# A change to a kernel

A Trainium2 kernel in Tile. Each change is traced through the code before it is run; then its result is given, and at the end why.

## The inputs

From the reference program:

~~~python
D_MODEL = 4096
BATCH = 1
SEQ = 256
DEPTH = 1
MIX_W = D_MODEL
HEAD_DIM = 128
ATTN_W = MIX_W // 2
CONV_W = MIX_W - ATTN_W
N_ATTN_HEADS = ATTN_W // HEAD_DIM
N_CONV_GROUPS = CONV_W // HEAD_DIM
BLOCK = 256
TOPK = 3
QCHUNK = 32
CONV_WIDTH = 3
NUM_BUCKETS = 32
MAX_DISTANCE = 128
EPS = 1e-6
PROJ_W = 4 * ATTN_W + 4 * CONV_W
kernel_name = "hymba_moba_shortconv_t5bias"
_drawn_inputs = setup_inputs
def setup_inputs(seed: int = 0) -> dict:
    key = jax.random.key(seed)
    ks = jax.random.split(key, 8)
    x = jax.random.normal(ks[0], (BATCH, SEQ, D_MODEL), jnp.float32)
    norm_gain = 1.0 + 0.02 * jax.random.normal(ks[1], (DEPTH, D_MODEL), jnp.float32)
    w_in = jax.random.normal(ks[2], (DEPTH, D_MODEL, PROJ_W), jnp.float32) * D_MODEL ** -0.5
    conv_w = jax.random.normal(ks[3], (DEPTH, CONV_WIDTH, CONV_W), jnp.float32) * CONV_WIDTH ** -0.5
    w_out = jax.random.normal(ks[4], (DEPTH, ATTN_W + CONV_W, D_MODEL), jnp.float32) * (ATTN_W + CONV_W) ** -0.5
    rel_bias = 0.5 * jax.random.normal(ks[5], (NUM_BUCKETS, N_ATTN_HEADS), jnp.float32)
    final_gain = 1.0 + 0.02 * jax.random.normal(ks[6], (D_MODEL,), jnp.float32)
    return {"x": x, "norm_gain": norm_gain, "w_in": w_in, "conv_w": conv_w,
            "w_out": w_out, "rel_bias": rel_bias, "final_gain": final_gain}
def setup_inputs(seed=0):
    import zlib
    import numpy as np
    out = dict(_drawn_inputs(seed))
    spreads = {}
    factors = {'norm_gain': 3.477, 'final_gain': 7.926, 'rel_bias': 5.913}
    for name, (base, spread) in spreads.items():
        noise = np.random.default_rng([zlib.crc32(name.encode()), seed]).standard_normal(out[name].shape)
        drawn = base * np.exp(spread * noise) if base else spread * noise
        out[name] = jnp.asarray(drawn.astype(out[name].dtype))
    for name, factor in factors.items():
        out[name] = (out[name] * factor).astype(out[name].dtype)
    return out
~~~

## The kernel

This version passes the check below.

~~~python
from contextlib import ExitStack
import numpy as np
import concourse.bass as bass
import concourse.tile as tile
from concourse import mybir
from concourse._compat import with_exitstack
from concourse.masks import make_identity
F32 = mybir.dt.float32
F32R = mybir.dt.float32r
BF16 = mybir.dt.bfloat16
AF = mybir.ActivationFunctionType
ALU = mybir.AluOpType
AX = mybir.AxisListType
P = 128
S = 256
D = 4096
KT = D // P
NQ = KT // 2
H = 16
HG = 4
NDP = 4
EPS = 1e-6
SCALE = 128 ** -0.5
MASKED = -1e30
B = 512
QUAD = 4 * B
WARM = 12
AHEAD = 2
RING = 3
SLOT = 4
LO = 4
HI = 2
LEAD = 2
KEPT = 13
BUCKETS = 32
COPIES = 32
EDGES = [16, 19, 21, 24, 27, 31, 35, 40, 46, 52, 59, 67, 77, 87, 99, 113]
SEVEN = frozenset((0, 2, 4, 6, 8, 10, 12))
FIRST = (1, 3, 5, 7, 0, 9, 2, 11, 4, 8, 6, 10, 13, 12, 14, 15)
USUAL = (0, 1, 2, 3, 4, 5, 6, 7, 8, 9, 10, 11, 12, 13, 14, 15)
N_PAIRS = 16
PAIRS = [x for g in range(4) for x in (((0, 1), g), ((2, 3), g))]
PAIRS += [x for g in range(4) for x in (((4, 6), g), ((7, 5), g))]
ORDERS = [FIRST] + [USUAL] * (N_PAIRS - 1) + [FIRST] + [USUAL] * (NDP - 1)
SEVENS = [SEVEN] * (N_PAIRS + NDP)
SEVENS[0] = SEVENS[N_PAIRS] = SEVEN - {0, 2, 4, 6}
SEVENS[1] = SEVEN - {0, 2}
RAISE = {(1, 1): 4, (1, 3): 6, (1, 12): 0, (1, 14): 2,
         (N_PAIRS, 6): 0, (N_PAIRS, 8): 2, (N_PAIRS, 10): 4, (N_PAIRS, 12): 6}
M_AT = {(15, 3): 1, (15, 5): 3, (15, 7): 5, (15, 8): 7, (15, 9): 0, (15, 10): 9, (15, 11): 2,
        (15, 13): 11, (15, 14): 4, (15, 15): 8, (16, 0): 6, (16, 2): 10, (16, 3): 13, (16, 5): 12,
        (16, 7): 14, (16, 9): 15}
@with_exitstack
def hymba_layer(ctx: ExitStack, tc: tile.TileContext, xT, xres, gain, w, convw, wout,
                relb, onehot, fgain, out):
    nc = tc.nc
    PSUM = bass.MemoryType.PSUM
    ps_ = ctx.enter_context(tc.tile_pool(name="ps", bufs=1, space=PSUM))
    dram = ctx.enter_context(tc.tile_pool(name="dram", bufs=1, space=bass.MemoryType.DRAM))
    const = ctx.enter_context(tc.tile_pool(name="const", bufs=1, side="left"))
    g_sb = const.tile([P, KT], F32, name="g_sb")
    ident = const.tile([P, P], F32, name="ident")
    make_identity(nc, ident)
    rT = const.tile([P, 2], F32, name="rT")
    rQ = const.tile([P, 2], F32, name="rQ")
    cw = const.tile([P, 16, 3], F32, name="cw")
    sx = const.tile([P, 2, NDP], F32, name="sx")
    ss = const.tile([P, 2, 2 * NDP], F32, name="ss")
    const.tile([P, 8], F32, name="pad")
    bias_d = dram.tile([H, COPIES, 384], F32, name="bias_d")
    m_d = dram.tile([NQ, P, 4 * P], F32, name="m_d")
    kt = ctx.enter_context(tc.tile_pool(name="kt", bufs=1, side="left"))
    wp = ctx.enter_context(tc.tile_pool(name="wp", bufs=1, side="left"))
    ep = ctx.enter_context(tc.tile_pool(name="ep", bufs=1, side="left"))
    right = ExitStack()
    pool = right.enter_context(tc.tile_pool(name="attn", bufs=1, side="right"))
    cur = {"pool": pool}
    def bank(n):
        return ps_.tile([P, 512], F32, name=f"p{n}")
    zero = pool.tile([P, 512], BF16, name="zero", tag="qk", bufs=2)
    nc.vector.memset(zero, 0.0)
    warm = bank(1)
    for _ in range(WARM):
        nc.tensor.matmul(warm, zero[:, :P], zero, start=True, stop=True)
    spare = const.tile([P, 2], F32, name="spare")
    nc.scalar.copy(spare, zero[:, :2])
    A = {}
    def operands(q):
        A[q] = kt.tile([P, 7 if q in SEVEN else 4, 2, P], F32R, name=f"k{q}")
        return A[q]
    def sums_of(c):
        for dst, a, b, op in ((4, 0, 2, ALU.subtract), (5, 4, 1, ALU.subtract),
                              (6, 3, 5, ALU.add), (0, 1, 0, ALU.subtract)):
            nc.vector.tensor_tensor(c[:, dst], c[:, a], c[:, b], op)
    def parts(dst, c):
        nc.scalar.copy(dst[:, :, 0], c)
        nc.vector.tensor_tensor(dst[:, :, 1], c, dst[:, :, 0].bitcast(F32), ALU.subtract)
    def x_load(q):
        xr = pool.tile([P, 2, S], F32, name="xr", tag="pt", bufs=4)
        nc.sync.dma_start(xr, xT[q].rearrange("p (k t) -> p k t", k=2))
        return xr
    def x_scaled(q, xr):
        c = ep.tile([P, 8, P], F32, name="c", bufs=2)
        for j in range(2):
            nc.scalar.activation(c[:, 2 * j:2 * j + 2], xr[:, j].rearrange("p (a b) -> p a b", a=2),
                                 AF.Copy, scale=g_sb[:, 2 * q + j:2 * q + j + 1])
        return c
    def x_parts(q, xr):
        dst = operands(q)
        if q in SEVENS[0]:
            c = x_scaled(q, xr)
            sums_of(c)
            parts(dst, c[:, :7])
            return
        for j in range(2):
            d, xk = dst[:, 2 * j:2 * j + 2], xr[:, j].rearrange("p (a b) -> p a b", a=2)
            g = g_sb[:, 2 * q + j:2 * q + j + 1]
            nc.scalar.activation(d[:, :, 0], xk, AF.Copy, scale=g)
            nc.vector.scalar_tensor_tensor(d[:, :, 1], xk, g, d[:, :, 0].bitcast(F32),
                                           op0=ALU.mult, op1=ALU.subtract)
    def m_load(q):
        c = ep.tile([P, 8, P], F32, name="c", bufs=2)
        nc.sync.dma_start(c[:, :4], m_d[q].rearrange("p (a b) -> p a b", a=4))
        return c
    def m_parts(q, c):
        dst = operands(q)
        if q in SEVENS[N_PAIRS]:
            sums_of(c)
            parts(dst, c[:, :7])
        else:
            parts(dst[:, :4], c[:, :4])
    def made_up(q, c):
        sums_of(c)
        parts(A[q][:, 4:7], c[:, 4:7])
        parts(A[q][:, :1], c[:, :1])
    def squares(n):
        p, t = divmod(n, 2)
        xq = pool.tile([P, 2, B], F32, name="xq", tag="qk"[t]).rearrange("p n c -> p (n c)")
        nc.sync.dma_start(xq, xres[p][:, t * 2 * B:(t + 1) * 2 * B])
        nc.scalar.activation(xq, xq, AF.Square, accum_out=sx[:, t, p:p + 1])
    def rsqrt(dst, ps, n):
        v = const.tile([P, n], F32, name="rs_v", tag=f"rs_v{n}")
        s = const.tile([P, n], F32, name="rs_s", tag=f"rs_s{n}")
        nc.vector.tensor_scalar(v, ps, 1.0 / D, EPS, op0=ALU.mult, op1=ALU.add)
        nc.scalar.activation(s, v, AF.Sqrt)
        nc.vector.reciprocal(dst, s)
        nc.vector.tensor_tensor(s, dst, dst, ALU.mult)
        nc.vector.tensor_tensor(s, s, v, ALU.mult)
        nc.vector.tensor_scalar(s, s, -0.5, 1.5, op0=ALU.mult, op1=ALU.add)
        nc.vector.tensor_tensor(dst, dst, s, ALU.mult)
    def token_scale():
        s2 = const.tile([P, 2], F32, name="s2x")
        nc.vector.tensor_reduce(s2, sx, axis=AX.X, op=ALU.add)
        rsqrt(rT, s2, 2)
        nc.vector.tensor_scalar(rQ, rT, SCALE, None, op0=ALU.mult)
    def r_(t):
        return rT[:, t:t + 1]
    def bias_rows():
        tab = pool.tile([BUCKETS + 1, H], F32, name="tab", tag="lg", bufs=2)
        nc.vector.memset(tab, MASKED)
        nc.sync.dma_start(tab[:BUCKETS], relb)
        oh = pool.tile([BUCKETS + 1, 384], F32, name="oh", tag="bt", bufs=2)
        nc.sync.dma_start(oh, onehot)
        ps = bank(5)
        nc.tensor.matmul(ps[:H, :384], tab, oh, start=True, stop=True)
        row = pool.tile([H, 384], F32, name="row", tag="lg", bufs=2)
        nc.vector.tensor_copy(row, ps[:H, :384])
        return row
    def bias_store(row):
        nc.sync.dma_start(bias_d, row[:, None, :].to_broadcast([H, COPIES, 384]))
    V, Z, Q, K, QK, SM, PT, AM, BT, MT = [{} for _ in range(10)]
    def bias_load(h):
        if h >= H:
            return
        bt = BT[h] = pool.tile([P, 384], F32, name="bt", bufs=2)
        base = bias_d.offset + h * COPIES * 384
        for a in range(0, P, COPIES):
            for c0, c1, at in ((0, S, P - 1), (S, 384, S - 1)):
                nc.sync.dma_start(bt[a:a + COPIES, c0:c1],
                                  bass.AP(tensor=bias_d.tensor, offset=base + at - a,
                                          ap=[[383, COPIES], [1, c1 - c0]]))
    def turn(h, n):
        g, c = h // HG, (h % HG) * P
        ps = bank(n)
        for i, src in enumerate((Q, K)):
            for t in range(2):
                nc.tensor.transpose(ps[:, i * S + t * P:i * S + (t + 1) * P], src[g][:, t, c:c + P], ident)
        QK[h] = pool.tile([P, 512], F32, name="qk", bufs=2)
        nc.scalar.copy(QK[h], ps)
    def scores(h, n):
        qk, bt = QK.pop(h), BT.pop(h)
        ps = bank(n)
        nc.tensor.matmul(ps[:, :S], qk[:, P:S], qk[:, S:], start=True, stop=True)
        nc.tensor.matmul(ps[:, S:384], qk[:, :P], qk[:, S:384], start=True, stop=True)
        lg = pool.tile([P, 384], F32, name="lg", bufs=2)
        nc.vector.tensor_tensor(lg, ps[:, :384], bt, ALU.add)
        bias_load(h + 2)
        st = pool.tile([P, 6], F32, name="st", bufs=5)
        for i, (a, b) in enumerate(((0, S), (S, 384))):
            nc.vector.tensor_reduce(st[:, i:i + 1], lg[:, a:b], axis=AX.X, op=ALU.max, negate=True)
            nc.scalar.activation(lg[:, a:b], lg[:, a:b], AF.Exp, bias=st[:, i:i + 1],
                                 accum_out=st[:, 2 + i:3 + i])
        nc.vector.reciprocal(st[:, 4:6], st[:, 2:4])
        SM[h] = lg, st
    def probs(h, n):
        ps = bank(n)
        lg, st = SM[h]
        for j in range(3):
            nc.tensor.transpose(ps[:, j * P:(j + 1) * P], lg[:, j * P:(j + 1) * P], ident)
        PT[h] = pool.tile([P, 2 * S], F32, name="pt", bufs=4)[:, :384]
        nc.scalar.copy(PT[h], ps[:, :384])
    def values(h, n):
        g, c = h // HG, (h % HG) * P
        v, pt = V[g][:, :, c:c + P], PT.pop(h)
        st = SM.pop(h)[1]
        ps = bank(n)
        nc.tensor.matmul(ps[:, :P], pt[:, S:], v[:, 0], start=True, stop=True)
        nc.tensor.matmul(ps[:, P:S], pt[:, :P], v[:, 0], start=True, stop=False)
        nc.tensor.matmul(ps[:, P:S], pt[:, P:S], v[:, 1], start=False, stop=True)
        AM[h] = pool.tile([P, 2, P], F32, name="am", bufs=2)
        for t in range(2):
            nc.vector.scalar_tensor_tensor(AM[h][:, t], ps[:, t * P:(t + 1) * P], st[:, 5 - t:6 - t],
                                           Z[g][:, t, c:c + P], op0=ALU.mult, op1=ALU.mult)
    def m_tile(k):
        if k % 2 == 0:
            if k < H:
                t = ep.tile([P, 8, P], F32, name="c", bufs=2)[:, :4].rearrange("p (k a) c -> p k (a c)", k=2)
            else:
                t = cur["pool"].tile([P, 2, S], F32, name="mt", bufs=2)
            MT[k // 2] = t
        return MT[k // 2][:, k % 2]
    def m_store(k):
        if k % 2:
            nc.sync.dma_start(m_d[k // 2], MT.pop(k // 2).rearrange("p k t -> p (k t)"))
    def mixed(h, n):
        am = AM.pop(h)
        ps = bank(n)
        for t in range(2):
            nc.tensor.transpose(ps[:, t * P:(t + 1) * P], am[:, t], ident)
        nc.scalar.copy(m_tile(h), ps[:, :S])
        m_store(h)
    cv = {}
    right2 = ExitStack()
    def open_conv():
        right.close()
        cur["pool"] = right2.enter_context(tc.tile_pool(name="conv", bufs=1, side="right"))
        nc.sync.dma_start(cw, convw)
    def conv(k, n):
        j = (k % 4) * P
        s, b = cv["s"][:, :, j:j + P], cv["b"][:, :, j:j + P]
        ps = bank(n)
        for t in range(2):
            nc.tensor.transpose(ps[:, t * P:(t + 1) * P], s[:, t], ident)
        for t in range(2):
            nc.tensor.transpose(ps[:, S + t * P:S + (t + 1) * P], b[:, t], ident)
        y = cur["pool"].tile([P, S], F32, name="y", bufs=2)
        nc.scalar.activation(y, ps[:, :S], AF.Copy, scale=cw[:, k, 2:3])
        for i in (1, 2):
            nc.vector.scalar_tensor_tensor(y[:, i:], ps[:, :S - i], cw[:, k, 2 - i:3 - i], y[:, i:],
                                           op0=ALU.mult, op1=ALU.add)
        nc.vector.tensor_tensor(m_tile(16 + k), ps[:, S:], y, ALU.mult)
        m_store(16 + k)
    ENDS = ((3, 1, 1, "v"), (2, 1, 0, "e"), (4, 0, 0, "u"), (8, 0, 1, "w"))
    def early(acc):
        e, v, u, w_ = (ep.tile([P, B], F32, name=f"e{i}") for i in range(4))
        nc.scalar.copy(e, acc[1])
        nc.vector.tensor_tensor(v, acc[6], e, ALU.add)
        nc.vector.tensor_tensor(u, acc[7], v, ALU.add)
        nc.vector.tensor_tensor(v, acc[5], v, ALU.subtract)
        nc.vector.tensor_tensor(w_, acc[5], u, ALU.subtract)
        return {"e": e, "v": v, "u": u, "w": w_}
    def scaled(es, rows):
        for _, t, n, name in ENDS:
            nc.scalar.activation(es[name], es[name], AF.Copy, scale=rows[n][:, t:t + 1])
    def scaled(e, r):
        nc.scalar.activation(e, e, AF.Copy, scale=r)
    def two_done(dsts, rows):
        acc, es = cur["acc"], cur["es"]
        for b_, t, n, name in ENDS:
            nc.vector.scalar_tensor_tensor(dsts[n][:, t], acc[b_], rows[n][:, t:t + 1], es[name],
                                           op0=ALU.mult, op1=ALU.add)
    def qk_end(g):
        Q[g], K[g] = (pool.tile([P, 2, B], F32, name=x) for x in "qk")
        two_done((Q[g], K[g]), (rQ, rT))
    def vz_end(g):
        V[g], Z[g] = (pool.tile([P, 2, B], F32, name=x, tag=y) for x, y in ("vq", "zk"))
        two_done((V[g], Z[g]), (rT, rT))
        nc.scalar.activation(Z[g], Z[g], AF.Silu)
    def hc_end(g):
        if g == 0:
            open_conv()
        h, s = cur["pool"].tile([P, 2, B], F32, name="ch", tag="hz"), cur["pool"].tile([P, 2, B], F32, name="s")
        cv["s"] = s
        two_done((h, s), (rT, rT))
        nc.vector.tensor_tensor(s, s, h, ALU.mult)
    def zb_end(g):
        z, b = cur["pool"].tile([P, 2, B], F32, name="cz", tag="hz"), cur["pool"].tile([P, 2, B], F32, name="b")
        cv["b"] = b
        two_done((z, b), (rT, rT))
        nc.scalar.activation(z, z, AF.Silu)
        nc.vector.tensor_tensor(b, b, z, ALU.mult)
    fin = {}
    def open_out():
        right2.close()
        fin["pool"] = ctx.enter_context(tc.tile_pool(name="fin", bufs=1, side="right"))
        fin["hg"] = fin["pool"].tile([P, 2, D], F32, name="hg")
        out_load(0)
    def out_load(p):
        nc.sync.dma_start(fin["hg"][:, :, 2 * p * B:2 * (p + 1) * B], xres[p].rearrange("p (t f) -> p t f", t=2))
    def gain_load(p):
        gf = fin["gf"] = ep.tile([P, 8, P], F32, name="c", bufs=2).rearrange("p n c -> p (n c)")
        nc.sync.dma_start(gf, bass.AP(tensor=fgain.tensor, offset=fgain.offset + p * 2 * B,
                                      ap=[[0, P], [1, 2 * B]]))
    def row_of(p, t, n):
        c = 2 * p + n
        return fin["hg"][:, t, c * B:(c + 1) * B]
    def out_early(p, acc):
        v, u = (ep.tile([P, B], F32, name=f"e{i}") for i in range(2))
        x11, x12, x21, x22 = row_of(p, 1, 0), row_of(p, 1, 1), row_of(p, 0, 0), row_of(p, 0, 1)
        nc.scalar.copy(v, acc[1])
        nc.vector.tensor_tensor(x11, x11, v, ALU.add)
        nc.vector.tensor_tensor(v, acc[6], v, ALU.add)
        nc.vector.tensor_tensor(u, acc[7], v, ALU.add)
        nc.vector.tensor_tensor(v, acc[5], v, ALU.subtract)
        nc.vector.tensor_tensor(x12, x12, v, ALU.add)
        nc.vector.tensor_tensor(x21, x21, u, ALU.add)
        nc.vector.tensor_tensor(u, acc[5], u, ALU.subtract)
        nc.vector.tensor_tensor(x22, x22, u, ALU.add)
        gain_load(p)
    def out_end(p, ts=(1, 0), accs=(2, 3, 4, 8)):
        for b_, t, n, _ in ENDS:
            if t not in ts or b_ not in accs:
                continue
            hh = row_of(p, t, n)
            nc.vector.tensor_tensor(hh, cur["acc"][b_], hh, ALU.add)
            sq = ep.tile([P, B], F32, name=f"e{2 + n}")
            nc.scalar.activation(sq, hh, AF.Square, accum_out=ss[:, t, 2 * p + n:2 * p + n + 1])
            nc.vector.tensor_tensor(hh, hh, fin["gf"][:, n * B:(n + 1) * B], ALU.mult)
    def finish(t):
        s2 = const.tile([P, 1], F32, name="s2", bufs=2)
        nc.vector.tensor_reduce(s2, ss[:, t], axis=AX.X, op=ALU.add)
        rf = const.tile([P, 1], F32, name="rf", bufs=2)
        rsqrt(rf, s2, 1)
        for n, (a, b) in enumerate(((0, 512), (512, 1024), (1024, 2048), (2048, 3072), (3072, 4096))):
            row = fin["hg"][:, t, a:b]
            if n == 2:
                nc.scalar.activation(row, row, AF.Copy, scale=rf)
            else:
                nc.vector.tensor_scalar(row, row, rf, None, op0=ALU.mult)
            nc.sync.dma_start(out[t * P:(t + 1) * P, a:b], row)
    quads = [(p, i, q) for p, order in enumerate(ORDERS) for i, q in enumerate(order)]
    raws, xrs, halves, sums, kept_at = {}, {}, {}, {}, []
    def load(n):
        if n >= len(quads):
            return
        p, i, q = quads[n]
        raw = raws[n] = wp.tile([P, QUAD], F32, name="raw", bufs=AHEAD + 1)
        src = w[n] if n < w.shape[0] else wout[n - w.shape[0]]
        if p == 0:
            if i == 0:
                nc.scalar.dma_start(g_sb, gain)
                xr = xrs[q] = pool.tile([P, 2, S], F32, name="xr", tag="pt", bufs=4)
                for j, engine in enumerate((nc.sync, nc.scalar)):
                    engine.dma_start(xr[:, j], xT[q][:, j * S:(j + 1) * S])
            else:
                xrs[q] = x_load(q)
        if n < LEAD:
            for j in range(4):
                nc.sync.dma_start(raw[:, j * B:(j + 1) * B], src[:, j * B:(j + 1) * B])
        else:
            nc.sync.dma_start(raw, src)
    def units_of(n):
        p, i, q = quads[n]
        if q in SEVENS[p]:
            return [(n, "raw", 1, (((1, 1),), ((6, 3),), ((3, 2),))),
                    (n, "sum", 0, (((4, 5),), ((0, 7),))),
                    (n, "sum", 2, (((5, 6),), ((2, 4),)))]
        a, b = (((1, 3), (0, 8)), ((1, 2), (0, 4))), (((3, 3), (2, 8)), ((3, 2), (2, 4)))
        if n < LEAD or p == N_PAIRS + NDP - 1 and i >= KEPT:
            return [(n, "raw", 0, a), (n, "raw", 2, b)]
        return [(n, "raw", 0, a + b)]
    units = [u for n in range(len(quads)) for u in units_of(n)]
    def split(u):
        n, kind, at, products = units[u]
        first = u == 0 or units[u - 1][0] != n
        p, i, q = quads[n]
        if first:
            load(n + AHEAD)
            if p == 0:
                x_parts(q, xrs.pop(q))
            if q in SEVENS[p]:
                raw = raws[n].rearrange("p (b c) -> p b c", b=4)
                t = sums[n] = wp.tile([P, 4, B], F32, name="sum")
                nc.vector.tensor_tensor(t[:, :2], raw[:, 1:3], raw[:, :1].to_broadcast([P, 2, B]), ALU.add)
                nc.vector.tensor_tensor(t[:, 2], t[:, 0], raw[:, 2], ALU.add)
                nc.vector.tensor_tensor(t[:, 3], t[:, 2], raw[:, 3], ALU.add)
        src = raws[n] if kind == "raw" else sums[n].rearrange("p b c -> p (b c)")
        m = len(products) * B
        src = src[:, at * B:at * B + m]
        if p == N_PAIRS + NDP - 1 and i >= KEPT:
            spot = USUAL[2 * len(kept_at):]
            kept_at.append(u)
            hi, lo = (kt.tile([P, 7 if k in SEVEN else 4, 2, P], F32R, name=f"k{k}")
                      .rearrange("p n h c -> p (n h c)") for k in spot[:2])
        else:
            hi = wp.tile([P, SLOT * B], F32R, name="hi", bufs=RING)
            lo = wp.tile([P, SLOT * B], F32R, name="lo", bufs=RING)
        step = B if n < LEAD else min(m, LO * B)
        for a in range(0, m, step):
            half = step if step < 2 * HI * B else HI * B
            for b in range(a, a + step, half):
                nc.scalar.copy(hi[:, b:b + half], src[:, b:b + half])
            c = slice(a, a + step)
            nc.vector.tensor_tensor(lo[:, c], src[:, c], hi[:, c].bitcast(F32), ALU.subtract)
        halves[u] = hi, lo
    def tasks_of(p):
        t = {}
        def put(at, f, *a):
            t.setdefault(at, []).append((f, a))
        if p < 8 and p % 2:
            for j, (at, banks) in enumerate(zip(((4, 7, 14), (6, 10, 17), (9, 13, 20), (12, 16, 23)),
                                                ((1, 7, 5), (6, 1, 6), (5, 7, 7), (6, 1, 5)))):
                for f, a_, n in zip((turn, scores, probs), at, banks):
                    put(a_, f, p // 2 * HG + j, n)
        elif 2 <= p <= 8:
            for j, (at, banks) in enumerate(zip(((4, 8), (8, 12), (12, 16), (16, 20)),
                                                ((1, 7), (6, 5), (1, 7), (6, 5)))):
                for f, a_, n in zip((values, mixed), at, banks):
                    put(a_, f, (p - 2) // 2 * HG + j, n)
        elif p == N_PAIRS + 1:
            put(8, nc.scalar.activation, spare[:, :1], ss[:, 0, :1], AF.Sqrt)
        elif p in (10, 12, 14):
            for j in range(4):
                put(4 + 5 * j, conv, (p - 10) // 2 * 4 + j, (1, 6, 7, 5)[j])
        return t
    ENDERS = ([x for g in range(4) for x in ((qk_end, g), (vz_end, g))]
              + [x for g in range(4) for x in ((hc_end, g), (zb_end, g))])
    m_order = list(M_AT.values())
    m_raw = {}
    acc = {}
    for n in range(AHEAD):
        load(n)
    split(0)
    split(1)
    last_seven = [max(i for i, q in enumerate(o) if q in SEVENS[p]) for p, o in enumerate(ORDERS)]
    plan = {}
    for u, (n, kind, at, products) in enumerate(units):
        for pr in products:
            for a_, b_ in pr:
                plan.setdefault((quads[n][0], b_), []).append((u, a_))
    first_of = {pb: x[0] for pb, x in plan.items()}
    last_of = {pb: x[-1] for pb, x in plan.items()}
    def block(u, hi, lo, b0, a_, b_):
        p, i, q = quads[units[u][0]]
        h_, l_ = hi[:, b0 * B:(b0 + 1) * B], lo[:, b0 * B:(b0 + 1) * B]
        s0, s1 = first_of[p, b_] == (u, a_), last_of[p, b_] == (u, a_)
        if s0:
            acc[b_] = bank(b_)
        a, b = A[q][:, a_, 0], A[q][:, a_, 1]
        nc.tensor.matmul(acc[b_], a, h_, start=s0, stop=False)
        nc.tensor.matmul(acc[b_], b, h_, start=False, stop=False)
        nc.tensor.matmul(acc[b_], a, l_, start=False, stop=s1)
    behind, tasks, kept, raised = None, {}, [], {}
    for u, (n, kind, at, products) in enumerate(units):
        p, i, q = quads[n]
        if u + 2 < len(units):
            split(u + 2)
        start_of_quad = u == 0 or units[u - 1][0] != n
        end_of_quad = u + 1 == len(units) or units[u + 1][0] != n
        if start_of_quad and i == 0:
            behind, tasks = None, {}
            if p == N_PAIRS:
                behind = 0
                tasks = {5 + 5 * j: [(conv, (12 + j, (1, 6, 7, 5)[j]))] for j in range(4)}
                tasks[22] = [(open_out, ())]
            elif p > N_PAIRS:
                out_load(p - N_PAIRS)
        hi, lo = halves.pop(u)
        late = u in kept_at
        if late:
            kept.append((u, hi, lo, products))
        for b0, pr in enumerate(products):
            for a_, b_ in pr:
                if late and b_ in (3, 2):
                    continue
                block(u, hi, lo, b0, a_, b_)
                if behind is not None:
                    behind += 1
                    for f, args in tasks.pop(behind, []):
                        f(*args)
        if not end_of_quad:
            continue
        if p == 0:
            if 4 <= i < 4 + 2 * NDP:
                squares(i - 4)
            if i == 0:
                row = bias_rows()
            if i == 12:
                token_scale()
        if p == 1 and i in (0, 4, 5):
            if i:
                bias_load(i - 4)
            else:
                bias_store(row)
        if i == last_seven[p]:
            assert not tasks
            behind, tasks = 0, tasks_of(p)
            if p < N_PAIRS:
                es = cur["es"] = early(acc)
                rows = (rQ if p < 8 and p % 2 == 0 else rT, rT)
                for j, (_, t, c, name) in enumerate(ENDS):
                    tasks.setdefault(5 + 3 * j, []).append((scaled, (es[name], rows[c][:, t:t + 1])))
            else:
                out_early(p - N_PAIRS, acc)
        if (p, i) in M_AT:
            if not m_raw:
                m_raw[M_AT[p, i]] = m_load(M_AT[p, i])
            at = m_order.pop(0)
            assert at == M_AT[p, i]
            m_parts(at, m_raw.pop(at))
            if m_order:
                m_raw[m_order[0]] = m_load(m_order[0])
        if (p, i + 1) in RAISE:
            q = RAISE[p, i + 1]
            raised[q] = x_load(q) if p < N_PAIRS else m_load(q)
        if (p, i) in RAISE:
            q = RAISE[p, i]
            made_up(q, x_scaled(q, raised.pop(q)) if p < N_PAIRS else raised.pop(q))
        if i == NQ - 1:
            assert not tasks, (p, tasks)
            cur["acc"] = dict(acc)
            if p < N_PAIRS:
                ENDERS[p][0](ENDERS[p][1])
            elif p < N_PAIRS + NDP - 1:
                out_end(p - N_PAIRS)
    out_end(NDP - 1, (0,))
    finish(0)
    for acc_ in (3, 2):
        for u, hi, lo, products in kept:
            for b0, pr in enumerate(products):
                for a_, b_ in pr:
                    if b_ == acc_:
                        block(u, hi, lo, b0, a_, b_)
        out_end(NDP - 1, (1,), (acc_,))
    finish(1)
_OUTS = [((S, D), "float32")]
def _layout(x, norm_gain, w_in, conv_w, w_out, rel_bias, final_gain):
    def blocks(src, order, c1, c2):
        b1, b2 = src[:, :, c1:c1 + B], src[:, :, c2:c2 + B]
        return [np.concatenate((b2[2 * q], b1[2 * q], b2[2 * q + 1], b1[2 * q + 1]), axis=1) for q in order]
    w = w_in[0].reshape(KT, P, 4 * 4096)
    w_quads = []
    for p, ((c1, c2), g) in enumerate(PAIRS):
        w_quads += blocks(w, ORDERS[p], c1 * 2048 + g * B, c2 * 2048 + g * B)
    w_quads = np.stack(w_quads)
    wo = w_out[0].reshape(KT, P, D)
    wo_quads = []
    for p in range(NDP):
        wo_quads += blocks(wo, ORDERS[N_PAIRS + p], 2 * p * B, (2 * p + 1) * B)
    wo_quads = np.stack(wo_quads)
    dist = 255 - np.arange(384)
    bucket = np.where(dist < 0, BUCKETS,
                      np.where(dist < 16, dist, 15 + np.searchsorted(EDGES, dist, side="right")))
    onehot = (bucket[None, :] == np.arange(BUCKETS + 1)[:, None]).astype(np.float32)
    return {
        "xT": x[0].T.reshape(NQ, 2, P, S).transpose(0, 2, 1, 3).reshape(NQ, P, 2 * S),
        "xres": x[0].reshape(2, P, NDP, 2 * B).transpose(2, 1, 0, 3).reshape(NDP, P, 4 * B),
        "gain": norm_gain[0].reshape(KT, P).T,
        "w": w_quads,
        "convw": conv_w[0].reshape(3, 16, P).transpose(2, 1, 0),
        "wout": wo_quads,
        "relb": rel_bias,
        "onehot": onehot,
        "fgain": final_gain,
    }
def kernel(**inputs):
    import concourse.bacc as _bacc
    from concourse.bass_utils import run_bass_kernel_spmd as _run
    laid = _layout(**{k: np.asarray(v) for k, v in inputs.items()})
    nc = _bacc.Bacc("TRN2", target_bir_lowering=False, num_devices=1,
                    dynamic_dma_scratch_size=1024)
    arrays, args = {}, []
    for name, a in laid.items():
        a = np.ascontiguousarray(a)
        arrays[f"in_{name}_dram"] = a
        args.append(nc.dram_tensor(f"in_{name}_dram", a.shape, mybir.dt.from_np(a.dtype),
                                   kind="ExternalInput").ap())
    for i, (shape, dtype) in enumerate(_OUTS):
        dt = mybir.dt.from_np(np.dtype(dtype))
        args.append(nc.dram_tensor(f"out_{i}_dram", shape, dt, kind="ExternalOutput").ap())
    with tile.TileContext(nc) as tc:
        hymba_layer(tc, *args)
    r = _run(nc, [arrays], core_ids=[0])
    return r.results[0]["out_0_dram"][None]
~~~

## The check

Each version is built for the chip and then run in the instruction-level simulator with its race detector on. The run must end, and the outputs must be finite and agree with the reference within bounds. A version can fail by a data race, a semaphore race, a deadlock, NaN or inf, wrong values, a read of memory that it has not written, or a refusal by the build. The simulator fills memory that was never written with NaN and refuses most reads of bytes that still belong to an earlier tile. Tile gives a tile its slot at its first write; tiles of one tag take their slots in the order in which the code first writes them, while other ready work may be reordered; a deadlock over slots is found when the kernel is built.

## Change 1, to the kernel above

~~~diff
--- before.py
+++ after.py
@@ -30,12 +30,13 @@
 SLOT = 4
 LO = 4
 HI = 2
+AHEAD_HI = 8
 LEAD = 2
 KEPT = 13
 BUCKETS = 32
 COPIES = 32
 EDGES = [16, 19, 21, 24, 27, 31, 35, 40, 46, 52, 59, 67, 77, 87, 99, 113]
-SEVEN = frozenset((0, 2, 4, 6, 8, 10, 12))
+SEVEN = frozenset((0, 2, 3, 5, 7, 8, 10, 12))
 FIRST = (1, 3, 5, 7, 0, 9, 2, 11, 4, 8, 6, 10, 13, 12, 14, 15)
 USUAL = (0, 1, 2, 3, 4, 5, 6, 7, 8, 9, 10, 11, 12, 13, 14, 15)
 N_PAIRS = 16
@@ -43,10 +44,11 @@
 PAIRS += [x for g in range(4) for x in (((4, 6), g), ((7, 5), g))]
 ORDERS = [FIRST] + [USUAL] * (N_PAIRS - 1) + [FIRST] + [USUAL] * (NDP - 1)
 SEVENS = [SEVEN] * (N_PAIRS + NDP)
-SEVENS[0] = SEVENS[N_PAIRS] = SEVEN - {0, 2, 4, 6}
-SEVENS[1] = SEVEN - {0, 2}
-RAISE = {(1, 1): 4, (1, 3): 6, (1, 12): 0, (1, 14): 2,
-         (N_PAIRS, 6): 0, (N_PAIRS, 8): 2, (N_PAIRS, 10): 4, (N_PAIRS, 12): 6}
+SEVENS[0] = SEVENS[N_PAIRS] = SEVEN - {0, 2, 3, 5, 7}
+SEVENS[1] = SEVEN - {0, 2, 3, 5}
+SEVENS[N_PAIRS + 1] = SEVEN - {0, 2}
+RAISE = {(1, 3): 7, (1, 5): 0, (1, 7): 2, (1, 9): 3, (1, 11): 5,
+         (N_PAIRS, 6): 3, (N_PAIRS, 8): 5, (N_PAIRS, 11): 7, (N_PAIRS + 1, 5): 0, (N_PAIRS + 1, 7): 2}
 M_AT = {(15, 3): 1, (15, 5): 3, (15, 7): 5, (15, 8): 7, (15, 9): 0, (15, 10): 9, (15, 11): 2,
         (15, 13): 11, (15, 14): 4, (15, 15): 8, (16, 0): 6, (16, 2): 10, (16, 3): 13, (16, 5): 12,
         (16, 7): 14, (16, 9): 15}
@@ -405,7 +407,7 @@
         else:
             hi = wp.tile([P, SLOT * B], F32R, name="hi", bufs=RING)
             lo = wp.tile([P, SLOT * B], F32R, name="lo", bufs=RING)
-        step = B if n < LEAD else min(m, LO * B)
+        step = B if n < LEAD else m if m < 4 * B else LO * B
         for a in range(0, m, step):
             half = step if step < 2 * HI * B else HI * B
             for b in range(a, a + step, half):
@@ -450,16 +452,18 @@
                 plan.setdefault((quads[n][0], b_), []).append((u, a_))
     first_of = {pb: x[0] for pb, x in plan.items()}
     last_of = {pb: x[-1] for pb, x in plan.items()}
-    def block(u, hi, lo, b0, a_, b_):
+    def block(u, hi, lo, b0, a_, b_, what="hl"):
         p, i, q = quads[units[u][0]]
         h_, l_ = hi[:, b0 * B:(b0 + 1) * B], lo[:, b0 * B:(b0 + 1) * B]
         s0, s1 = first_of[p, b_] == (u, a_), last_of[p, b_] == (u, a_)
-        if s0:
+        if s0 and "h" in what:
             acc[b_] = bank(b_)
         a, b = A[q][:, a_, 0], A[q][:, a_, 1]
-        nc.tensor.matmul(acc[b_], a, h_, start=s0, stop=False)
-        nc.tensor.matmul(acc[b_], b, h_, start=False, stop=False)
-        nc.tensor.matmul(acc[b_], a, l_, start=False, stop=s1)
+        if "h" in what:
+            nc.tensor.matmul(acc[b_], a, h_, start=s0, stop=False)
+            nc.tensor.matmul(acc[b_], b, h_, start=False, stop=False)
+        if "l" in what:
+            nc.tensor.matmul(acc[b_], a, l_, start=False, stop=s1)
     behind, tasks, kept, raised = None, {}, [], {}
     for u, (n, kind, at, products) in enumerate(units):
         p, i, q = quads[n]
@@ -479,11 +483,14 @@
         late = u in kept_at
         if late:
             kept.append((u, hi, lo, products))
-        for b0, pr in enumerate(products):
-            for a_, b_ in pr:
-                if late and b_ in (3, 2):
-                    continue
-                block(u, hi, lo, b0, a_, b_)
+        todo = [(b0, a_, b_) for b0, pr in enumerate(products) for a_, b_ in pr
+                if not (late and b_ in (3, 2))]
+        g = AHEAD_HI if len(products) > 2 and not late else 1
+        for j0 in range(0, len(todo), g):
+            for x in todo[j0:j0 + g] if g > 1 else ():
+                block(u, hi, lo, *x, what="h")
+            for x in todo[j0:j0 + g]:
+                block(u, hi, lo, *x, what="l" if g > 1 else "hl")
                 if behind is not None:
                     behind += 1
                     for f, args in tasks.pop(behind, []):
~~~

### Trace

1. Hunks in order.
- `AHEAD_HI = 8`; `SEVEN` grows from seven quads to {0,2,3,5,7,8,10,12}: shapes of `k{q}` in pool `kt`, unit counts, the `kept_at` tiles.
- `SEVENS[0]`, `SEVENS[16]` = {8,10,12}; `SEVENS[1]` = {7,8,10,12}; `SEVENS[17]` = {3,5,7,8,10,12}; new `RAISE`: touches `A[q]`, tag `c` (2 slots), tag `pt` (4 slots).
- `step`: m is 1024, 1536 or 2048, so both forms give m.
- `block` gains `what`.
- Units of more than two products issue all "h" matmuls, then all "l" matmuls; tasks fire after "l".

2. Space. Per partition a seven tile is 7·2·128·4 = 7168 B, a four tile 4096 B. `kt` was 7·7168 + 9·4096 = 87040 B and becomes 8·7168 + 8·4096 = 90112 B, 3072 B more. In the last pair `spot` names tiles in order: i=13, 14, 15 are all plain, two units each, six units, k0 to k11; shapes follow `SEVEN` as in `operands`.

Other left pools:
- `wp`: raw 3·8192, hi 3·8192, lo 3·8192, sum 8192 = 81920.
- `ep`: c 2·4096, e0 to e3 4·2048 = 16384.
- `const`: g_sb 128, ident 512, cw 192, and about fifteen small tags at 32 B: near 1350.

Left total: about 189770.

Right side, `attn`: tags q and k 4096 each, qk 2·2048, pt 4·2048, bt 2·1536, lg 2·1536, st 5·32, am 2·1024 = 28832. `conv`: hz, s, b 12288, y 2048, mt 4096 = 18432. `fin`: hg 2·4096·4 = 32768.

The peak is with `fin`: about 222540 B. The Trainium skill, "SBUF — State Buffer", gives 224 KiB active per partition, 229376 B, less the descriptor scratch, which the kernel sets to `dynamic_dma_scratch_size=1024`: 228352 B. About 5800 B stay free, so the growth fits on this count.

3. Kept tiles. A kept unit has two products, m = 1024 columns; a four tile holds 4·2·128 = 1024. Does reallocating k0 to k11 wait on readers not yet issued? The first kept split runs two units ahead of quad 13. Quad 12 is a seven quad with three units, so it runs during quad 12's second unit and takes k0, k1. k2,k3 follow at the third unit; k10,k11 during quad 14. Every such quad was read earlier, and k12 to k15 are untouched.

4. Does every seven quad hold made-up operands before first seven use and plain operands until then? `made_up(q)` overwrites slot 0 of `A[q]` at the end of quad i.
- Pair 1 is `USUAL`, so i = q. (1,3):7 comes before quad 7 uses seven form, and pair 0 used it plain. (1,5):0, (1,7):2, (1,9):3, (1,11):5 each follow the plain use at i = 0, 2, 3, 5. Pair 2 then has all eight.
- Pair 16 order is 1,3,5,7,0,9,2,11,4,8,6,10,13,12,14,15. Quad 3 is used at i=1, raised at 6; quad 5 at 2, raised at 8; quad 7 at 3, raised at 11. Quads 8, 10, 12 get `sums_of` in `m_parts`.
- Pair 17 uses 0 and 2 plain at i=0, 2, and raises them at 5 and 7, ahead of pair 18.
- `m_parts` for 3, 5, 7 writes `dst[:, :4]` of a seven tile; slots 4 to 6 come from `made_up` before pair 17 reads them.
- `m_d[0..7]` are stored by `mixed` by pair 8, so each `m_load` of these reads written DRAM.

5. Tag `c`, two slots, pair 16. Counting the two slots in turn, it is enough that the readers of allocation k−2 are issued before allocation k.
- After (16,3): raw(12) live. (16,5): `m_parts(12)`, load raw(14), then `m_load(3)` into raw(12)'s slot, already read.
- (16,6): `made_up(3)`. (16,7): `m_parts(14)`, raw(15) takes raised(3)'s slot, `m_load(5)` takes raw(14)'s.
- (16,8): `made_up(5)`. (16,9): `m_parts(15)`. (16,10): `m_load(7)` takes raw(15)'s slot; (16,11): `made_up(7)`.
- (16,13), `last_seven`: `gain_load(0)` takes raised(5)'s slot; `out_end(0)` reads it at (16,15).
- (17,4) `m_load(0)` takes raised(7)'s slot, consumed at (17,5); (17,6) `m_load(2)` takes the gain slot, read already; `gain_load(1)` at (17,12) follows `made_up(0)`.

No allocation waits on a later reader. In pair 1, `x_load` on tag `pt` falls at i = 2 to 10, before the `probs` tasks after i=12, and `PT` tiles do not yet exist; `x_scaled` tiles are read at once.

6. Accumulation flags under the reorder. Seven "raw" unit: banks 1, 3, 2, three products, g = 8. Each bank gets a·h, b·h, then a·l later, with other banks between. The Trainium skill, "PSUM — Partial Sum Buffer", says a first matmul clears written-bits only in its own bank, and each accumulator fills its own bank. Plain unit `a + b`: eight items on banks 3,8,2,4,3,8,2,4. Where such a unit opens a pair (pair 1 and 17, quad 0), `first_of` is (u,1) for bank 3 and (u,0) for bank 8, the first "h" on each, so `start=True` comes first and (3,3) accumulates. At the last unit, `last_of` for bank 3 is (u,3), whose "l" is the final matmul on that bank: `stop` lands last. `acc[b_]` is allocated once, in the "h" pass. Two-product units and late units keep "hl". Each bank is still opened inside its pair: 1, 5, 6, 7 at the first seven quad; bank 8 at plain quads only, 1 at the latest.

7. Task counts. `behind` still rises once per item. After `last_seven` = 12, three plain quads give 24 items, covering task 23; pairs 0 and 16 have `last_seven` = 13 and 16 items, covering 14 and nothing. Those tasks use banks 1, 5, 6, 7, already read by `early`, while the "h" passes use 2, 3, 4, 8.

Pair 16 `conv` tasks at 5, 10, 15, 20 and `open_out` at 22 fall in quads i=0 to 2; the first seven quad is i=9. `conv(14)` and `conv(15)` store `m_d[15]` at item 20, before its load at (16,7); `m_d[14]` is stored at item 10, loaded at (16,5). Pair 17's task at 8 reads `ss[:, 0, :1]`, written by `out_end(0)`.

8. Ring `hi`/`lo`, three slots: `split(u + 2)` takes the slot of unit u−1, whose matmuls are all issued. Tag `sum`, one slot: quads 2,3 and 7,8 are now adjacent sevens. `split` of quad 3's first unit runs at quad 2's second unit, when `split` of quad 2's last sum unit was issued one step earlier; all readers of the old `sum` precede the new write. `raw`: `load(n + 2)` takes quad n−1's slot, whose splits are all issued.

9. Weighing. No fault was found in operands, slot order, flags or task counts. The tightest point is the 3072 B growth of `kt`, with about 5800 B free by the count of step 2, which rests on the small scratch size. The riskiest new access is the write of `sum` for adjacent seven quads, closed by the order of `split(u + 2)`. The version is expected to pass.

Verdict before the run: it passes the check (chance of passing: 80 in 100).

### Result

The version passed the check.

## Why change 1 passed

A near version read memory that it had not written, or went out of bounds:

~~~text
RuntimeError: Attempt to read data for psum tensor p1_543 (id: 8) accessed memory that's potentially conflicting with
  - p1_536 (line 80, id: 7)
~~~

From that version to this one:

~~~diff
--- before.py
+++ after.py
@@ -37,5 +37,5 @@
 COPIES = 32
 EDGES = [16, 19, 21, 24, 27, 31, 35, 40, 46, 52, 59, 67, 77, 87, 99, 113]
-SEVEN = frozenset((0, 2, 4, 6, 8, 10, 12))
+SEVEN = frozenset((0, 2, 3, 5, 7, 8, 10, 12))
 FIRST = (1, 3, 5, 7, 0, 9, 2, 11, 4, 8, 6, 10, 13, 12, 14, 15)
 USUAL = (0, 1, 2, 3, 4, 5, 6, 7, 8, 9, 10, 11, 12, 13, 14, 15)
@@ -45,8 +45,9 @@
 ORDERS = [FIRST] + [USUAL] * (N_PAIRS - 1) + [FIRST] + [USUAL] * (NDP - 1)
 SEVENS = [SEVEN] * (N_PAIRS + NDP)
-SEVENS[0] = SEVENS[N_PAIRS] = SEVEN - {0, 2, 4, 6}
-SEVENS[1] = SEVEN - {0, 2}
-RAISE = {(1, 1): 4, (1, 3): 6, (1, 12): 0, (1, 14): 2,
-         (N_PAIRS, 6): 0, (N_PAIRS, 8): 2, (N_PAIRS, 10): 4, (N_PAIRS, 12): 6}
+SEVENS[0] = SEVENS[N_PAIRS] = SEVEN - {0, 2, 3, 5, 7}
+SEVENS[1] = SEVEN - {0, 2, 3, 5}
+SEVENS[N_PAIRS + 1] = SEVEN - {0, 2}
+RAISE = {(1, 3): 7, (1, 5): 0, (1, 7): 2, (1, 9): 3, (1, 11): 5,
+         (N_PAIRS, 6): 3, (N_PAIRS, 8): 5, (N_PAIRS, 11): 7, (N_PAIRS + 1, 5): 0, (N_PAIRS + 1, 7): 2}
 M_AT = {(15, 3): 1, (15, 5): 3, (15, 7): 5, (15, 8): 7, (15, 9): 0, (15, 10): 9, (15, 11): 2,
         (15, 13): 11, (15, 14): 4, (15, 15): 8, (16, 0): 6, (16, 2): 10, (16, 3): 13, (16, 5): 12,
@@ -407,5 +408,5 @@
             hi = wp.tile([P, SLOT * B], F32R, name="hi", bufs=RING)
             lo = wp.tile([P, SLOT * B], F32R, name="lo", bufs=RING)
-        step = B if n < LEAD else min(m, LO * B)
+        step = B if n < LEAD else m if m < 4 * B else LO * B
         for a in range(0, m, step):
             half = step if step < 2 * HI * B else HI * B
@@ -456,5 +457,5 @@
         h_, l_ = hi[:, b0 * B:(b0 + 1) * B], lo[:, b0 * B:(b0 + 1) * B]
         s0, s1 = first_of[p, b_] == (u, a_), last_of[p, b_] == (u, a_)
-        if s0:
+        if s0 and "h" in what:
             acc[b_] = bank(b_)
         a, b = A[q][:, a_, 0], A[q][:, a_, 1]
~~~

The weakest place was the split of `block` into an "h" and an "l" pass. In a unit of more than two products, `block` runs twice for the same `(u, a_, b_)`, and where that item opens its bank `s0` is true both times. The line `if s0 and "h" in what:` keeps `acc[b_] = bank(b_)` to the first call. The original's bare `if s0:` was safe because each item called `block` once.

The near version kept `if s0:`. In pair 0 the two-product units open banks 3, 8, 2 and 4. Bank 1 is the first accumulator opened under `g > 1`, at quad 8. The "h" pass fills one `p1` tile. The "l" pass takes a second, and `matmul(acc[b_], a, l_, start=False, stop=s1)` accumulates onto bytes that tile never wrote. This is the pair named: `p1_543` reads bytes still owned by `p1_536`. The warm-up tile, banks 3, 8, 2 and 4, and the tile of `bias_rows` are the first six PSUM tiles, so these two are the seventh and eighth, as `id: 7` and `id: 8` say. The gap of seven fits the six "h" matmuls between the two allocations.

The deciding rule comes from the check and the message: most reads of bytes that still belong to an earlier tile are refused, and this one was. The Trainium skill, "PSUM — Partial Sum Buffer", ties written-bits to the physical bank. With `bufs=1`, the chip would likely add onto the old sum instead; this was not run.

The trace in hindsight. The forecast was right. Step 6 decided it: "`acc[b_]` is allocated once, in the "h" pass". Step 9 ranked `sum` as the riskiest access, though the near version broke at this allocation.

Step 5 does not keep to its own count at "raw(15) takes raised(3)'s slot, `m_load(5)` takes raw(14)'s". By its own k−2 count, raw(15) follows raw(14) and `m_load(5)` follows raised(3). Both were already read, so the finding stands.

Step 6 is incomplete at "(pair 1 and 17, quad 0)": pair 16 also opens with a plain `a + b` unit, at quad 1. The same argument covers it.

Step 2 recounts to 222528 B used and 5824 B free. Its limit of 228352 B took `dynamic_dma_scratch_size=1024` as bytes per partition, which nothing printed states; the build settles that the 3072 B growth fits.

To carry over. When a routine that opens a PSUM accumulator is split into two passes over the same item, check that the tile allocation runs only in the pass that carries `start=True`. Test it at the first bank opened under the split.
